# A change to a kernel

A Trainium2 kernel in Tile. Each change is traced through the code before it is run; then its result is given, and at the end why.

## The reference

~~~python
import numpy as np
def setup_inputs():
    batch, seq, dim, hidden = 16, 256, 512, 2048
    return {
        "x": np.random.randn(batch, seq, dim).astype(np.float32),
        "w1": np.random.randn(dim, hidden * 2).astype(np.float32),
        "w2": np.random.randn(hidden, dim).astype(np.float32),
    }
def reference(x: np.ndarray, w1: np.ndarray, w2: np.ndarray) -> np.ndarray:
    h = x @ w1
    gate, value = np.split(h, 2, axis=-1)
    h = np.maximum(gate, 0) * value
    return (h @ w2).astype(np.float32)
import numpy as _np_drawn
_drawn = setup_inputs
def setup_inputs():
    _np_drawn.random.seed(210056761)
    return _drawn()
~~~

## The kernel

This version passes the check below.

~~~python
from contextlib import ExitStack
import concourse.bass as bass
import concourse.tile as tile
from concourse import bass_utils, mybir
from concourse._compat import with_exitstack
from concourse.masks import make_identity
dt = mybir.dt
F32, F32R, F16 = dt.float32, dt.float32r, dt.float16
ADD, SUB = mybir.AluOpType.add, mybir.AluOpType.subtract
MAX, MULT = mybir.AluOpType.max, mybir.AluOpType.mult
LE, GE, LT, ABS_MAX = (getattr(mybir.AluOpType, n) for n in ("is_le", "is_ge", "is_lt", "abs_max"))
COPY, SQUARE = mybir.ActivationFunctionType.Copy, mybir.ActivationFunctionType.Square
ENG = mybir.EngineType
P = 128
TH = 512
PERIOD = 7
NWARM = 10
NFILL = 8
NPLAIN = 2
HIGH, LOW = 512.0, 32.0
GS = 2.0 ** -19
SLOT = {"P1": 0, "P5": 1, "P2": 3, "P6": 4, "P3": 5, "P7": 9, "P4": 13}
HALF = 256
NHC = 8
@with_exitstack
def kernel_body(ctx: ExitStack, tc: tile.TileContext, x, w1, w2, out):
    nc = tc.nc
    x2 = x.flatten_outer_dims()
    out2 = out.flatten_outer_dims()
    flagpool = ctx.enter_context(tc.tile_pool(name="flagpool", bufs=1))
    flag = flagpool.tile([1, 1], dt.int32, name="flag")
    with ExitStack() as fast:
        unfit = fast_way(fast, tc, x2, w1, w2, out2, flag)
    with tc.If(unfit > 0):
        with ExitStack() as general:
            general_way(general, tc, x2, w1, w2, out2)
def general_way(ctx, tc, x2, w1, w2, out2):
    nc = tc.nc
    T, D = x2.shape
    H, DO = w2.shape
    NK, NH = D // P, H // P
    wp = ctx.enter_context(tc.tile_pool(name="g_w", bufs=1))
    xp = ctx.enter_context(tc.tile_pool(name="g_x", bufs=2))
    ps = ctx.enter_context(tc.tile_pool(name="g_ps", bufs=2, space=bass.MemoryType.PSUM))
    ident = wp.tile([P, P], F32, name="g_ident")
    make_identity(nc, ident)
    w1_sb = wp.tile([P, NK, 2 * H], F32R, name="g_w1")
    w2_sb = wp.tile([P, NH, DO], F32R, name="g_w2")
    for k in range(NK):
        for j in range(0, 2 * H, 1024):
            t = xp.tile([P, 1024], F32, name="g_t", tag="g_t")
            nc.sync.dma_start(out=t, in_=w1[k * P:(k + 1) * P, j:j + 1024])
            nc.vector.tensor_copy(out=w1_sb[:, k, j:j + 1024], in_=t)
    for h in range(NH):
        t = xp.tile([P, DO], F32, name="g_t", tag="g_t")
        nc.sync.dma_start(out=t, in_=w2[h * P:(h + 1) * P, :])
        nc.vector.tensor_copy(out=w2_sb[:, h], in_=t)
    for c in range(T // TH):
        xt = xp.tile([P, NK, TH], F32R, name="g_xt", tag="g_xt")
        for b in range(TH // P):
            t = xp.tile([P, D], F32, name="g_t", tag="g_t")
            nc.sync.dma_start(out=t, in_=x2[c * TH + b * P:c * TH + (b + 1) * P, :])
            for k in range(NK):
                p = ps.tile([P, TH], F32, name="g_p", tag="g_p")
                nc.tensor.transpose(p[:, :P], t[:, k * P:(k + 1) * P], ident)
                nc.vector.tensor_copy(out=xt[:, k, b * P:(b + 1) * P], in_=p[:, :P])
        g = xp.tile([P, NH, TH], F32R, name="g_g", tag="g_g", bufs=1)
        for h in range(NH):
            gate = ps.tile([P, TH], F32, name="g_p", tag="g_p")
            value = ps.tile([P, TH], F32, name="g_q", tag="g_q")
            for p, j in ((gate, h * P), (value, H + h * P)):
                for k in range(NK):
                    nc.tensor.matmul(p, w1_sb[:, k, j:j + P], xt[:, k, :], start=k == 0, stop=k == NK - 1)
            v = xp.tile([P, TH], F32, name="g_v", tag="g_v")
            nc.vector.tensor_copy(out=v, in_=value)
            nc.vector.scalar_tensor_tensor(out=g[:, h], in0=gate, scalar=0.0, in1=v, op0=MAX, op1=MULT)
        for b in range(TH // P):
            p = ps.tile([P, TH], F32, name="g_p", tag="g_p")
            for h in range(NH):
                nc.tensor.matmul(p[:, :DO], g[:, h, b * P:(b + 1) * P], w2_sb[:, h], start=h == 0, stop=h == NH - 1)
            o = xp.tile([P, DO], F32, name="g_o", tag="g_o")
            nc.vector.tensor_copy(out=o, in_=p[:, :DO])
            nc.sync.dma_start(out=out2[c * TH + b * P:c * TH + (b + 1) * P, :], in_=o)
def fast_way(ctx, tc, x2, w1, w2, out2, flag):
    nc = tc.nc
    T, D = x2.shape
    _, J = w1.shape
    H, DO = w2.shape
    SET = 2 * TH
    NS = T // SET
    NJ = H // P
    NP = NJ // 2
    NB = TH // P
    ctx.enter_context(tc.manual_schedule(engines={ENG.PE, ENG.DVE, ENG.Activation, ENG.Pool, ENG.SP}))
    wpool = ctx.enter_context(tc.tile_pool(name="wpool", bufs=1))
    xpool = ctx.enter_context(tc.tile_pool(name="xpool", bufs=1))
    gpool = ctx.enter_context(tc.tile_pool(name="gpool", bufs=1))
    tmp = ctx.enter_context(tc.tile_pool(name="tmp", bufs=4))
    dpool = ctx.enter_context(tc.tile_pool(name="dpool", bufs=1, space=bass.MemoryType.DRAM))
    psx = ctx.enter_context(tc.tile_pool(name="psx", bufs=3, space=bass.MemoryType.PSUM))
    psy = ctx.enter_context(tc.tile_pool(name="psy", bufs=3, space=bass.MemoryType.PSUM))
    psw = ctx.enter_context(tc.tile_pool(name="psw", bufs=2, space=bass.MemoryType.PSUM))
    w1_v = w1.rearrange("(e p) (g j) -> p e g j", p=P, g=2)
    w2_v = w2.rearrange("(hc p) n -> p hc n", p=P)
    x_v = x2.rearrange("(s b p) d -> s p b d", p=P, b=2 * NB)
    out_v = out2.rearrange("(s h b p) n -> s h b p n", p=P, b=NB, h=2)
    wr = [wpool.tile([P, 4, 2, 2 * P], F16, name=f"wr{i}") for i in range(NP)]
    wt = [wpool.tile([P, 4, 2, 2 * P], F16, name=f"wt{i}") for i in range(NP)]
    w2_sb = wpool.tile([P, NJ, DO], F16, name="w2_sb")
    v_t = {n: wpool.tile([P, NHC, HALF], F16, name=f"v_{n}") for n in ("T1", "T2", "T3", "T4")}
    x16 = {s: dpool.tile([SET, D], F16, name=f"x16_{s}") for s in range(1, NS)}
    NX = 2 * 2 * NB * NS
    NW = NX + 2 * NP
    st = wpool.tile([P, NW + NJ // 2], F32, name="st")
    W = {"B11": lambda i: wr[i][:, 0:2, 0], "B21": lambda i: wr[i][:, 2:4, 0],
         "B12": lambda i: wr[i][:, 0:2, 1], "B22": lambda i: wr[i][:, 2:4, 1],
         "T1": lambda i: wt[i][:, 0], "T2": lambda i: wt[i][:, 1],
         "T3": lambda i: wt[i][:, 2], "T4": lambda i: wt[i][:, 3]}
    V = {"B11": w2_sb[:, :NHC, :HALF], "B12": w2_sb[:, :NHC, HALF:], "B21": w2_sb[:, NHC:, :HALF], "B22": w2_sb[:, NHC:, HALF:],
         **{n: t for n, t in v_t.items()}}
    def turned(op):
        for n, i0, i1, o in (("T1", "B12", "B11", SUB), ("T2", "B22", "T1", SUB), ("T3", "B22", "B12", SUB),
                             ("T4", "B21", "T2", SUB)):
            op(n, i0, i1, o)
    def w1_ops(i):
        turned(lambda n, a, b, o: nc.gpsimd.tensor_tensor(W[n](i), W[a](i), W[b](i), op=o))
    def w2_ops():
        turned(lambda n, a, b, o: nc.gpsimd.tensor_tensor(V[n], V[a], V[b], op=o))
    warm = tmp.tile([P, 2, TH], F32, name="warm", tag="tmp")
    warm_b = warm.rearrange("p a t -> p (a t)").bitcast(F16)
    nc.vector.memset(warm[:, 0], 0.0)
    ident = wpool.tile([P, P], F16, name="ident")
    def idle(n):
        for _ in range(n):
            t = psy.tile([P, TH], F32, name="Y", tag="Y")
            nc.tensor.matmul(t, warm_b[:, :P], warm_b[:, :TH], start=True, stop=True)
    def x_tiles():
        o = {f"A{h}": xpool.tile([P, 4, TH], F16, name=f"x_A{h}") for h in (1, 2)}
        for h in (1, 2):
            for k in (1, 2):
                o[f"A{h}{k}"] = o[f"A{h}"][:, 2 * k - 2:2 * k]
        for n in ("S1", "S2", "S3", "S4"):
            o[n] = xpool.tile([P, 2, TH], F16, name=f"x_{n}")
        return o
    SUMS = (("S1", "A21", "A22", ADD), ("S2", "S1", "A11", SUB), ("S4", "A12", "S2", SUB), ("S3", "A11", "A21", SUB))
    def x_sums(o):
        for n, i0, i1, op in SUMS:
            yield nc.vector.tensor_tensor(o[n], o[i0], o[i1], op=op)
    def look(t, at, of):
        sq = tmp.tile([P, 1024], F16, name="sq", tag="sq", bufs=1)
        sq = sq[:, :of] if len(t.shape) == 2 else sq[:, :of].rearrange("p (a b) -> p a b", a=t.shape[1])
        nc.scalar.activation(sq, t, SQUARE, scale=(P / of) ** 0.5, accum_out=st[:, at:at + 1])
    WX = {"P1": ("B11", "A11"), "P2": ("B21", "A12"), "P3": ("B22", "S4"), "P4": ("T4", "A22"),
          "P5": ("T1", "S1"), "P6": ("T2", "S2"), "P7": ("T3", "S3")}
    class Block:
        def __init__(self, xo, g, jb):
            self.xo, self.g, self.jb = xo, g, jb
        def mm(self, name, ps, fresh):
            wn, xn = WX[name]
            js = slice(self.jb % 2 * P, self.jb % 2 * P + P)
            for b in range(2):
                nc.tensor.matmul(ps, W[wn](self.jb // 2)[:, b, js], self.xo[xn][:, b, :],
                                 start=fresh and b == 0, stop=b == 1, skip_group_check=True)
        def P1(self):
            self.X = psx.tile([P, TH], F32, name="X", tag="X")
            self.mm("P1", self.X, True)
            self.Y = psy.tile([P, TH], F32, name="Y", tag="Y")
            nc.scalar.copy(out=self.Y, in_=self.X)
        def P5(self):
            self.W = psw.tile([P, TH], F32, name="W", tag="W")
            self.mm("P5", self.W, True)
            pu = tmp.tile([P, 2, TH], F32, name="pu", tag="tmp")
            self.p5, self.u2 = pu[:, 0], pu[:, 1]
            nc.scalar.activation(self.p5, self.W, COPY, scale=GS)
        def P2(self):
            self.mm("P2", self.X, False)
        def P6(self):
            self.mm("P6", self.Y, False)
            nc.scalar.activation(self.u2, self.Y, COPY, scale=GS)
        def P3(self):
            self.mm("P3", self.W, False)
            cc = tmp.tile([P, 2, TH], F32, name="cc", tag="tmp")
            self.c12, self.c22 = cc[:, 0], cc[:, 1]
            nc.vector.scalar_tensor_tensor(out=self.c12, in0=self.W, scalar=GS, in1=self.u2, op0=MULT, op1=ADD)
            nc.vector.scalar_tensor_tensor(out=self.g[:, self.jb, :TH], in0=self.X, scalar=0.0,
                                           in1=self.c12, op0=MAX, op1=MULT)
        def P7(self):
            self.mm("P7", self.Y, False)
            nc.vector.scalar_tensor_tensor(out=self.c22, in0=self.Y, scalar=GS, in1=self.p5, op0=MULT, op1=ADD)
        def P4(self):
            self.mm("P4", self.Y, False)
            nc.vector.scalar_tensor_tensor(out=self.g[:, self.jb, TH:], in0=self.Y, scalar=0.0,
                                           in1=self.c22, op0=MAX, op1=MULT)
    class Plain:
        def __init__(self, g, jb):
            self.g, self.jb = g, jb
        def products(self, h, a1, a2):
            js = slice(self.jb % 2 * P, self.jb % 2 * P + P)
            X = psx.tile([P, TH], F32, name="X", tag="X")
            Wt = psw.tile([P, TH], F32, name="W", tag="W")
            for a, gate, value in ((a1, "B11", "B12"), (a2, "B21", "B22")):
                for ps, wn in ((X, gate), (Wt, value)):
                    for b in range(2):
                        nc.tensor.matmul(ps, W[wn](self.jb // 2)[:, b, js], a[:, b, :], start=a is a1 and b == 0,
                                         stop=a is a2 and b == 1)
            v = tmp.tile([P, 2, TH], F32, name="v", tag="tmp")[:, 0]
            nc.scalar.activation(v, Wt, COPY, scale=GS)
            nc.vector.scalar_tensor_tensor(out=self.g[:, self.jb, h * TH:(h + 1) * TH], in0=X, scalar=0.0,
                                           in1=v, op0=MAX, op1=MULT)
    def g_ops(g, gs):
        q = {"A11": g[:, :NHC, :TH], "A12": g[:, NHC:, :TH], "A21": g[:, :NHC, TH:], "A22": g[:, NHC:, TH:]}
        return {**q, **gs}
    def g_sum(eng, go, n, h0, h1):
        for m, i0, i1, op in SUMS:
            if m == n:
                eng.tensor_tensor(go[n][:, h0:h1], go[i0][:, h0:h1], go[i1][:, h0:h1], op=op)
    def mm2_stream(s, go):
        last = s == NS - 1
        S = {}
        def mm(name, b, ps, fresh):
            vn, gn = WX[name]
            for k in range(NHC):
                nc.tensor.matmul(ps, go[gn][:, k, b * P:(b + 1) * P], V[vn][:, k, :], start=fresh and k == 0,
                                 stop=k == NHC - 1, skip_group_check=True)
                if k < NHC - 1:
                    yield
        def take(pool, nm):
            return pool.tile([P, TH], F32, name=nm, tag=nm)[:, :HALF]
        def step(name, b):
            d = S.setdefault(b, {})
            if name == "P1":
                d["X"] = take(psx, "X")
                yield from mm("P1", b, d["X"], True)
                d["Y"] = take(psy, "Y")
                nc.scalar.copy(out=d["Y"], in_=d["X"])
            elif name == "P5":
                d["W"] = take(psw, "W")
                yield from mm("P5", b, d["W"], True)
                d["pu"] = tmp.tile([P, 2, TH], F32, name="pv", tag="tmp")[:, :, :HALF]
                nc.scalar.activation(d["pu"][:, 0], d["W"], COPY, scale=1 / GS)
            elif name == "P2":
                yield from mm("P2", b, d["X"], False)
                d["o1"] = tmp.tile([P, DO], F32, name="o", tag="o", bufs=4)
                nc.scalar.activation(d["o1"][:, :HALF], d["X"], COPY, scale=1 / GS)
            elif name == "P6":
                yield from mm("P6", b, d["Y"], False)
                nc.scalar.activation(d["pu"][:, 1], d["Y"], COPY, scale=1 / GS)
            elif name == "P3":
                yield from mm("P3", b, d["W"], False)
                nc.vector.scalar_tensor_tensor(out=d["o1"][:, HALF:], in0=d["W"], scalar=1 / GS, in1=d["pu"][:, 1],
                                               op0=MULT, op1=ADD)
                nc.sync.dma_start(out=out_v[s, 0, b], in_=d["o1"])
            elif name == "P7":
                yield from mm("P7", b, d["Y"], False)
                d["o2"] = tmp.tile([P, DO], F32, name="o", tag="o", bufs=4)
                nc.vector.scalar_tensor_tensor(out=d["o2"][:, HALF:], in0=d["Y"], scalar=1 / GS, in1=d["pu"][:, 0],
                                               op0=MULT, op1=ADD)
                if last and b == NB - 1:
                    nc.sync.dma_start(out=out_v[s, 1, b, :, HALF:], in_=d["o2"][:, HALF:])
            else:
                yield from mm("P4", b, d["Y"], False)
                if last and b == NB - 1:
                    m = HALF // 2
                    nc.scalar.activation(d["o2"][:, :m], d["Y"][:, :m], COPY, scale=1 / GS)
                    nc.scalar.dma_start(out=out_v[s, 1, b, :, :m], in_=d["o2"][:, :m])
                    nc.vector.tensor_scalar(out=d["o2"][:, m:HALF], in0=d["Y"][:, m:], scalar1=1 / GS, scalar2=None,
                                            op0=MULT)
                    nc.sync.dma_start(out=out_v[s, 1, b, :, m:HALF], in_=d["o2"][:, m:HALF])
                else:
                    nc.scalar.activation(d["o2"][:, :HALF], d["Y"], COPY, scale=1 / GS)
                    nc.sync.dma_start(out=out_v[s, 1, b], in_=d["o2"])
            yield
        for b in range(0, NB, 2):
            for name in ("P1", "P2", "P5", "P6", "P3", "P7", "P4"):
                for c in (b, b + 1):
                    yield from step(name, c)
    MM2 = 7 * NB * NHC
    def advance(stream, n):
        for _ in range(n):
            if stream is None or next(stream, 0) == 0:
                return
    def fetch_w1(i):
        for g in range(2):
            nc.gpsimd.dma_start(out=wr[i][:, :, g], in_=w1_v[:, :, g, i * 2 * P:(i + 1) * 2 * P])
    def g_tiles():
        g = gpool.tile([P, NJ, SET], F16, name="g")
        gs = {n: gpool.tile([P, NHC, TH], F16, name=f"g_{n}") for n in ("S1", "S2", "S3", "S4")}
        return g, g_ops(g, gs)
    g, go = g_tiles()
    xn = go["S1"]
    def turn_first(o, h):
        for b in range(NB):
            pool, nm = (psx, "X") if b % 2 else (psw, "W")
            ps = pool.tile([P, 4, P], F16, name=nm, tag=nm)
            for e in range(4):
                nc.tensor.transpose(ps[:, e], xn[:, h * NB + b, e * P:(e + 1) * P], ident)
            copy = nc.scalar.copy if b % 2 else nc.vector.tensor_copy
            copy(out=o[f"A{h + 1}"][:, :, b * P:(b + 1) * P], in_=ps)
    for b in range(0, NB, 2):
        nc.gpsimd.dma_start(out=xn[:, b:b + 2], in_=x_v[0, :, b:b + 2])
    fetch_w1(0)
    make_identity(nc, ident)
    nc.gpsimd.dma_start(out=xn[:, NB:], in_=x_v[0, :, NB:])
    for i in range(1, 6):
        fetch_w1(i)
    xo = x_tiles()
    plain = [Plain(g, jb) for jb in range(NPLAIN)]
    idle(NWARM)
    turn_first(xo, 0)
    idle(NFILL)
    for p in plain:
        p.products(0, xo["A11"], xo["A12"])
    turn_first(xo, 1)
    sums = x_sums(xo)
    next(sums)
    plain[0].products(1, xo["A21"], xo["A22"])
    next(sums)
    plain[1].products(1, xo["A21"], xo["A22"])
    for _ in sums:
        pass
    def look_x(s, i):
        b = i // 2 if s == 0 else i // 2 % NB
        look(xn[:, b, i % 2 * 256:i % 2 * 256 + 256], 4 * NB * s + i, 256)
    def fetch_rows(s, h):
        t = xpool.tile([P, NB, D], F16, name="xn")
        nc.sync.dma_start(out=t, in_=x16[s][h * TH:(h + 1) * TH].rearrange("(b p) d -> p b d", p=P))
        return t
    def look_w1(i):
        look(wr[i // 2][:, :, i % 2], NX + i, 1024)
    def look_w2(i):
        look(w2_sb[:, 2 * i:2 * i + 2].rearrange("p h n -> p (h n)"), NW + i, 1024)
    def judge():
        n = st.shape[1]
        ok = wpool.tile([P, n], F32, name="ok")
        fit = wpool.tile([P, 2], F16, name="fit")
        nc.vector.tensor_scalar(out=ok, in0=st, scalar1=HIGH, scalar2=None, op0=LE)
        nc.vector.scalar_tensor_tensor(out=ok, in0=st, scalar=LOW, in1=ok, op0=GE, op1=MULT)
        nc.vector.memset(fit, 1.0)
        with nc.allow_low_precision("whole numbers below 2048"):
            nc.vector.tensor_reduce(out=fit[:, :1], in_=ok, axis=mybir.AxisListType.X, op=ADD)
        LOOKS[3, 14] = [lambda: count(fit, P * n)]
    def count(fit, n):
        ps = psx.tile([P, TH], F32, name="X", tag="X")
        nc.tensor.matmul(ps[:1, :1], fit[:, :1], fit[:, 1:], start=True, stop=True)
        nc.vector.tensor_scalar(out=flag, in0=ps[:1, :1], scalar1=n - 0.5, scalar2=None, op0=LT)
    LOOKS = {}
    def at_block(s, jb, f):
        LOOKS.setdefault((s, jb), []).append(f)
    for s in range(NS):
        for i in range(4 * NB):
            at_block(s, (4 if s == 0 else i // (2 * NB)) + i // 2, lambda s=s, i=i: look_x(s, i))
    for i in range(2 * NP):
        at_block(1 + i // NP, 8 + i % NP, lambda i=i: look_w1(i))
    for i in range(NJ // 2):
        at_block(3, 1 + i, lambda i=i: look_w2(i))
    at_block(3, 13, judge)
    def fetch_more(i):
        if i < NP:
            fetch_w1(i)
            return
        i -= NP
        if i < 4:
            nc.gpsimd.dma_start(out=w2_sb[:, 4 * i:4 * i + 4, :], in_=w2_v[:, 4 * i:4 * i + 4, :])
        elif i < 4 + NS - 1:
            s = i - 3
            nc.gpsimd.dma_start(out=x16[s], in_=x2[s * SET:(s + 1) * SET, :])
    prev = None
    TAIL = 8
    BY_DVE = 2
    queued = 6
    for s in range(NS):
        if s:
            g, go = g_tiles()
        first = NPLAIN if s == 0 else 0
        blocks = {jb: Block(xo, g, jb) for jb in range(first, NJ)}
        plan = {jb * PERIOD + at: (jb, n) for jb in blocks for n, at in SLOT.items()}
        last = NJ * PERIOD
        stream = mm2_stream(s, go)
        if s == 0:
            w1_ops(1)
        for at in range(first * PERIOD, last + PERIOD):
            if at in plan:
                jb, n = plan[at]
                if s == 0 and n == "P5" and jb % 2 == 0:
                    for _ in range(3):
                        fetch_more(queued)
                        queued += 1
                    if jb // 2 + 1 < NP:
                        w1_ops(jb // 2 + 1)
                    else:
                        w2_ops()
                        w1_ops(0)
                getattr(blocks[jb], n)()
                if n == "P1" and s and jb == 4:
                    xn = fetch_rows(s, 1)
                if n == "P6":
                    for f in LOOKS.get((s, jb), ()):
                        f()
                if n == "P4" and s:
                    if jb < NHC:
                        g_sum(nc.gpsimd, go, "S3", jb, jb + 1)
                    elif jb < NJ - BY_DVE:
                        for m in ("S1", "S2", "S4"):
                            g_sum(nc.gpsimd, go, m, jb - NHC, jb - NHC + 1)
            elif at >= last:
                advance(stream, 4)
            else:
                advance(prev, 4)
        if s == 0:
            for m in ("S1", "S2", "S4", "S3"):
                for h in (0, NHC // 2):
                    g_sum(nc.vector, go, m, h, h + NHC // 2)
        else:
            for m in ("S1", "S2", "S4"):
                g_sum(nc.vector, go, m, NHC - BY_DVE, NHC)
        done = 20
        if s + 1 < NS:
            xo = x_tiles()
            for h in range(2):
                for k in range(2):
                    nc.sync.dma_start_transpose(out=xo[f"A{h + 1}{k + 1}"],
                                                in_=x16[s + 1][h * TH:(h + 1) * TH, k * 256:k * 256 + 256])
            xn = fetch_rows(s + 1, 0)
            advance(stream, 100)
            for _ in x_sums(xo):
                pass
            advance(stream, MM2 - TAIL - 100 - done)
        else:
            unfit = nc.values_load(flag[0:1, 0:1], min_val=0, max_val=1,
                                   skip_runtime_bounds_check_because="a comparison wrote it")
            advance(stream, MM2)
        prev = stream
    return unfit
_INS = ['x', 'w1', 'w2']
_OUTS = [((16, 256, 512), 'float32')]
def kernel(**inputs):
    import numpy as _np
    import concourse.bacc as _bacc
    import concourse.tile as _tile
    from concourse import mybir as _mybir
    from concourse.bass_utils import run_bass_kernel_spmd as _run
    nc = _bacc.Bacc("TRN2", target_bir_lowering=False, num_devices=1)
    arrays, args = {}, []
    for name in _INS:
        a = _np.ascontiguousarray(inputs[name])
        if a.dtype.kind in "iu":
            a = a.astype(_np.int64)
        arrays[f"in_{name}_dram"] = a
        args.append(nc.dram_tensor(f"in_{name}_dram", a.shape, _mybir.dt.from_np(a.dtype), kind="ExternalInput").ap())
    for i, (shape, dtype) in enumerate(_OUTS):
        dt = _mybir.dt.from_np(_np.dtype(dtype))
        args.append(nc.dram_tensor(f"out_{i}_dram", shape, dt, kind="ExternalOutput").ap())
    with _tile.TileContext(nc) as tc:
        kernel_body(tc, *args)
    r = _run(nc, [arrays], core_ids=[0])
    got = tuple(r.results[0][f"out_{i}_dram"] for i in range(len(_OUTS)))
    return got[0]
~~~

## The check

Each version is built for the chip and then run in the instruction-level simulator with its race detector on. The run must end, and the outputs must be finite and agree with the reference within bounds. A version can fail by a data race, a semaphore race, a deadlock, NaN or inf, wrong values, a read of memory that it has not written, or a refusal by the build. The simulator fills memory that was never written with NaN and refuses most reads of bytes that still belong to an earlier tile. Tile gives a tile its slot at its first write; tiles of one tag take their slots in the order in which the code first writes them, while other ready work may be reordered; a deadlock over slots is found when the kernel is built.

## Change 1, to the kernel above

~~~diff
--- before.py
+++ after.py
@@ -14,9 +14,9 @@
 P = 128
 TH = 512
 PERIOD = 7
-NWARM = 10
-NFILL = 8
-NPLAIN = 2
+NWARM = 7
+NFILL = 4
+NPLAIN = 4
 HIGH, LOW = 512.0, 32.0
 GS = 2.0 ** -19
 SLOT = {"P1": 0, "P5": 1, "P2": 3, "P6": 4, "P3": 5, "P7": 9, "P4": 13}
@@ -31,7 +31,7 @@
     flag = flagpool.tile([1, 1], dt.int32, name="flag")
     with ExitStack() as fast:
         unfit = fast_way(fast, tc, x2, w1, w2, out2, flag)
-    with tc.If(unfit > 0):
+    with tc.If(unfit > 0, preferred_fallthrough_block=False):
         with ExitStack() as general:
             general_way(general, tc, x2, w1, w2, out2)
 def general_way(ctx, tc, x2, w1, w2, out2):
@@ -104,32 +104,42 @@
     w2_v = w2.rearrange("(hc p) n -> p hc n", p=P)
     x_v = x2.rearrange("(s b p) d -> s p b d", p=P, b=2 * NB)
     out_v = out2.rearrange("(s h b p) n -> s h b p n", p=P, b=NB, h=2)
-    wr = [wpool.tile([P, 4, 2, 2 * P], F16, name=f"wr{i}") for i in range(NP)]
-    wt = [wpool.tile([P, 4, 2, 2 * P], F16, name=f"wt{i}") for i in range(NP)]
+    CHUNKS = ((0, 2), (2, 2), (4, 2), (6, 2), (8, 4), (12, 4))
+    place = {jb + i: (c, i) for c, (jb, n) in enumerate(CHUNKS) for i in range(n)}
+    wr = [wpool.tile([P, 4, 2, n * P], F16, name=f"wr{c}") for c, (_, n) in enumerate(CHUNKS)]
+    wt = [wpool.tile([P, 4, 2, n * P], F16, name=f"wt{c}") for c, (_, n) in enumerate(CHUNKS)]
     w2_sb = wpool.tile([P, NJ, DO], F16, name="w2_sb")
     v_t = {n: wpool.tile([P, NHC, HALF], F16, name=f"v_{n}") for n in ("T1", "T2", "T3", "T4")}
     x16 = {s: dpool.tile([SET, D], F16, name=f"x16_{s}") for s in range(1, NS)}
     NX = 2 * 2 * NB * NS
     NW = NX + 2 * NP
     st = wpool.tile([P, NW + NJ // 2], F32, name="st")
-    W = {"B11": lambda i: wr[i][:, 0:2, 0], "B21": lambda i: wr[i][:, 2:4, 0],
-         "B12": lambda i: wr[i][:, 0:2, 1], "B22": lambda i: wr[i][:, 2:4, 1],
-         "T1": lambda i: wt[i][:, 0], "T2": lambda i: wt[i][:, 1],
-         "T3": lambda i: wt[i][:, 2], "T4": lambda i: wt[i][:, 3]}
+    def W(name, jb, n=1):
+        c, i = place[jb]
+        raw = {"B11": (0, 0), "B21": (2, 0), "B12": (0, 1), "B22": (2, 1)}
+        js = slice(i * P, (i + n) * P)
+        if name in raw:
+            e, g = raw[name]
+            return wr[c][:, e:e + 2, g, js]
+        return wt[c][:, int(name[1]) - 1, :, js]
     V = {"B11": w2_sb[:, :NHC, :HALF], "B12": w2_sb[:, :NHC, HALF:], "B21": w2_sb[:, NHC:, :HALF], "B22": w2_sb[:, NHC:, HALF:],
          **{n: t for n, t in v_t.items()}}
+    TURNS = (("T1", "B12", "B11", SUB), ("T2", "B22", "T1", SUB), ("T3", "B22", "B12", SUB), ("T4", "B21", "T2", SUB))
     def turned(op):
-        for n, i0, i1, o in (("T1", "B12", "B11", SUB), ("T2", "B22", "T1", SUB), ("T3", "B22", "B12", SUB),
-                             ("T4", "B21", "T2", SUB)):
-            op(n, i0, i1, o)
-    def w1_ops(i):
-        turned(lambda n, a, b, o: nc.gpsimd.tensor_tensor(W[n](i), W[a](i), W[b](i), op=o))
-    def w2_ops():
-        turned(lambda n, a, b, o: nc.gpsimd.tensor_tensor(V[n], V[a], V[b], op=o))
+        for t in TURNS:
+            op(*t)
+    def w1_ops(eng, jb, n):
+        turned(lambda m, a, b, o: eng.tensor_tensor(W(m, jb, n), W(a, jb, n), W(b, jb, n), op=o))
+    def w2_op(eng, name, n=1):
+        for m, a, b, o in TURNS:
+            if m == name:
+                for h in range(0, NHC, NHC // n):
+                    hs = slice(h, h + NHC // n)
+                    eng.tensor_tensor(V[m][:, hs], V[a][:, hs], V[b][:, hs], op=o)
     warm = tmp.tile([P, 2, TH], F32, name="warm", tag="tmp")
     warm_b = warm.rearrange("p a t -> p (a t)").bitcast(F16)
     nc.vector.memset(warm[:, 0], 0.0)
-    ident = wpool.tile([P, P], F16, name="ident")
+    ident = {t: wpool.tile([P, P], t, name=f"ident{k}") for k, t in enumerate((F32, F16))}
     def idle(n):
         for _ in range(n):
             t = psy.tile([P, TH], F32, name="Y", tag="Y")
@@ -143,9 +153,6 @@
             o[n] = xpool.tile([P, 2, TH], F16, name=f"x_{n}")
         return o
     SUMS = (("S1", "A21", "A22", ADD), ("S2", "S1", "A11", SUB), ("S4", "A12", "S2", SUB), ("S3", "A11", "A21", SUB))
-    def x_sums(o):
-        for n, i0, i1, op in SUMS:
-            yield nc.vector.tensor_tensor(o[n], o[i0], o[i1], op=op)
     def look(t, at, of):
         sq = tmp.tile([P, 1024], F16, name="sq", tag="sq", bufs=1)
         sq = sq[:, :of] if len(t.shape) == 2 else sq[:, :of].rearrange("p (a b) -> p a b", a=t.shape[1])
@@ -157,9 +164,8 @@
             self.xo, self.g, self.jb = xo, g, jb
         def mm(self, name, ps, fresh):
             wn, xn = WX[name]
-            js = slice(self.jb % 2 * P, self.jb % 2 * P + P)
             for b in range(2):
-                nc.tensor.matmul(ps, W[wn](self.jb // 2)[:, b, js], self.xo[xn][:, b, :],
+                nc.tensor.matmul(ps, W(wn, self.jb)[:, b], self.xo[xn][:, b, :],
                                  start=fresh and b == 0, stop=b == 1, skip_group_check=True)
         def P1(self):
             self.X = psx.tile([P, TH], F32, name="X", tag="X")
@@ -194,18 +200,21 @@
     class Plain:
         def __init__(self, g, jb):
             self.g, self.jb = g, jb
-        def products(self, h, a1, a2):
-            js = slice(self.jb % 2 * P, self.jb % 2 * P + P)
-            X = psx.tile([P, TH], F32, name="X", tag="X")
-            Wt = psw.tile([P, TH], F32, name="W", tag="W")
-            for a, gate, value in ((a1, "B11", "B12"), (a2, "B21", "B22")):
-                for ps, wn in ((X, gate), (Wt, value)):
-                    for b in range(2):
-                        nc.tensor.matmul(ps, W[wn](self.jb // 2)[:, b, js], a[:, b, :], start=a is a1 and b == 0,
-                                         stop=a is a2 and b == 1)
+        def open_x(self):
+            self.X = psx.tile([P, TH], F32, name="X", tag="X")
+        def open_w(self):
+            self.W = psw.tile([P, TH], F32, name="W", tag="W")
+        def mm(self, side, a, q, n=1):
+            ts = slice(q * 256, (q + n) * 256)
+            ps = self.W if side else self.X
+            for e in range(4):
+                name = (("B11", "B21"), ("B12", "B22"))[side][e // 2]
+                nc.tensor.matmul(ps[:, ts], W(name, self.jb)[:, e % 2], a[:, e, ts], start=e == 0, stop=e == 3,
+                                 skip_group_check=True)
+        def close(self, h):
             v = tmp.tile([P, 2, TH], F32, name="v", tag="tmp")[:, 0]
-            nc.scalar.activation(v, Wt, COPY, scale=GS)
-            nc.vector.scalar_tensor_tensor(out=self.g[:, self.jb, h * TH:(h + 1) * TH], in0=X, scalar=0.0,
+            nc.scalar.activation(v, self.W, COPY, scale=GS)
+            nc.vector.scalar_tensor_tensor(out=self.g[:, self.jb, h * TH:(h + 1) * TH], in0=self.X, scalar=0.0,
                                            in1=v, op0=MAX, op1=MULT)
     def g_ops(g, gs):
         q = {"A11": g[:, :NHC, :TH], "A12": g[:, NHC:, :TH], "A21": g[:, :NHC, TH:], "A22": g[:, NHC:, TH:]}
@@ -214,6 +223,7 @@
         for m, i0, i1, op in SUMS:
             if m == n:
                 eng.tensor_tensor(go[n][:, h0:h1], go[i0][:, h0:h1], go[i1][:, h0:h1], op=op)
+    BESIDE = {}
     def mm2_stream(s, go):
         last = s == NS - 1
         S = {}
@@ -263,72 +273,129 @@
                     m = HALF // 2
                     nc.scalar.activation(d["o2"][:, :m], d["Y"][:, :m], COPY, scale=1 / GS)
                     nc.scalar.dma_start(out=out_v[s, 1, b, :, :m], in_=d["o2"][:, :m])
-                    nc.vector.tensor_scalar(out=d["o2"][:, m:HALF], in0=d["Y"][:, m:], scalar1=1 / GS, scalar2=None,
-                                            op0=MULT)
-                    nc.sync.dma_start(out=out_v[s, 1, b, :, m:HALF], in_=d["o2"][:, m:HALF])
+                    o3 = tmp.tile([P, DO], F32, name="o", tag="o", bufs=4)[:, :m]
+                    nc.vector.tensor_scalar(out=o3, in0=d["Y"][:, m:], scalar1=1 / GS, scalar2=None, op0=MULT)
+                    nc.sync.dma_start(out=out_v[s, 1, b, :, m:HALF], in_=o3)
                 else:
                     nc.scalar.activation(d["o2"][:, :HALF], d["Y"], COPY, scale=1 / GS)
                     nc.sync.dma_start(out=out_v[s, 1, b], in_=d["o2"])
             yield
-        for b in range(0, NB, 2):
-            for name in ("P1", "P2", "P5", "P6", "P3", "P7", "P4"):
-                for c in (b, b + 1):
-                    yield from step(name, c)
+        order = [("P1", 0), ("P1", 1), ("P1", 2), ("P2", 0), ("P2", 1), ("P2", 2)]
+        order += [(n, b) for n in ("P5", "P6", "P3", "P7", "P4") for b in (0, 1)]
+        order += [("P1", 3), ("P5", 2), ("P2", 3), ("P5", 3)]
+        order += [(n, b) for n in ("P6", "P3", "P7", "P4") for b in (2, 3)]
+        for i, (n, b) in enumerate(order):
+            for f in BESIDE.get((s, i), ()):
+                f()
+            yield from step(n, b)
     MM2 = 7 * NB * NHC
     def advance(stream, n):
         for _ in range(n):
             if stream is None or next(stream, 0) == 0:
                 return
-    def fetch_w1(i):
-        for g in range(2):
-            nc.gpsimd.dma_start(out=wr[i][:, :, g], in_=w1_v[:, :, g, i * 2 * P:(i + 1) * 2 * P])
+    def fetch_w1(c, g):
+        jb, n = CHUNKS[c]
+        nc.gpsimd.dma_start(out=wr[c][:, :, g], in_=w1_v[:, :, g, jb * P:(jb + n) * P])
+    def fetch_w2(i):
+        nc.gpsimd.dma_start(out=w2_sb[:, 4 * i:4 * i + 4, :], in_=w2_v[:, 4 * i:4 * i + 4, :])
+    def cast_x(s):
+        nc.gpsimd.dma_start(out=x16[s], in_=x2[s * SET:(s + 1) * SET, :])
     def g_tiles():
         g = gpool.tile([P, NJ, SET], F16, name="g")
         gs = {n: gpool.tile([P, NHC, TH], F16, name=f"g_{n}") for n in ("S1", "S2", "S3", "S4")}
         return g, g_ops(g, gs)
     g, go = g_tiles()
-    xn = go["S1"]
-    def turn_first(o, h):
-        for b in range(NB):
-            pool, nm = (psx, "X") if b % 2 else (psw, "W")
-            ps = pool.tile([P, 4, P], F16, name=nm, tag=nm)
+    xf = go["S1"].rearrange("p a t -> p (a t)").bitcast(F32).rearrange("p (b d) -> p b d", b=NB)
+    xh = go["S2"][:, :NB]
+    wl = g[:, NJ - 4:].rearrange("p a t -> p (a t)").bitcast(F32).rearrange("p (e g j) -> p e g j", e=4, g=2)
+    def turn_pair(o, b0):
+        for b in (b0, b0 + 1):
+            ps = psw.tile([P, 4, P], F32, name="W", tag="W")
             for e in range(4):
-                nc.tensor.transpose(ps[:, e], xn[:, h * NB + b, e * P:(e + 1) * P], ident)
+                nc.tensor.transpose(ps[:, e], xf[:, b, e * P:(e + 1) * P], ident[F32])
             copy = nc.scalar.copy if b % 2 else nc.vector.tensor_copy
-            copy(out=o[f"A{h + 1}"][:, :, b * P:(b + 1) * P], in_=ps)
-    for b in range(0, NB, 2):
-        nc.gpsimd.dma_start(out=xn[:, b:b + 2], in_=x_v[0, :, b:b + 2])
-    fetch_w1(0)
-    make_identity(nc, ident)
-    nc.gpsimd.dma_start(out=xn[:, NB:], in_=x_v[0, :, NB:])
-    for i in range(1, 6):
-        fetch_w1(i)
+            copy(out=o["A1"][:, :, b * P:(b + 1) * P], in_=ps)
+    def turn_half(o, b0, copy):
+        ps = psx.tile([P, 4, 2, P], F16, name="X", tag="X")
+        for b in range(2):
+            for e in range(4):
+                nc.tensor.transpose(ps[:, e, b], xh[:, b0 + b, e * P:(e + 1) * P], ident[F16])
+        copy(out=o["A2"][:, :, b0 * P:(b0 + 2) * P], in_=ps.rearrange("p e b t -> p e (b t)"))
+    def cast_w(g_):
+        nc.scalar.copy(out=wr[0][:, :2, g_], in_=wl[:, :2, g_])
+        nc.vector.tensor_copy(out=wr[0][:, 2:, g_], in_=wl[:, 2:, g_])
+    rows = {}
+    def look_x(s, i):
+        b = i // 2
+        t = rows[s, b // 2][:, b % 2] if s else (xf, xh)[b // NB][:, b % NB]
+        look(t[:, i % 2 * 256:i % 2 * 256 + 256], 4 * NB * s + i, 256)
+    for b in (0, 2):
+        nc.sync.dma_start(out=xf[:, b:b + 2], in_=x_v[0, :, b:b + 2])
+    for g_ in range(2):
+        nc.scalar.dma_start(out=wl[:, :, g_], in_=w1_v[:, :, g_, :2 * P])
+    fetch_w1(1, 0)
+    make_identity(nc, ident[F32])
+    fetch_w1(1, 1)
+    nc.gpsimd.dma_start(out=xh[:, :2], in_=x_v[0, :, NB:NB + 2])
+    make_identity(nc, ident[F16])
+    nc.gpsimd.dma_start(out=xh[:, 2:], in_=x_v[0, :, NB + 2:])
+    for c in range(2, len(CHUNKS)):
+        for g_ in range(2):
+            fetch_w1(c, g_)
     xo = x_tiles()
     plain = [Plain(g, jb) for jb in range(NPLAIN)]
     idle(NWARM)
-    turn_first(xo, 0)
+    cast_w(0)
+    turn_pair(xo, 0)
     idle(NFILL)
+    plain[0].open_x()
+    plain[1].open_x()
+    for p in plain[:2]:
+        p.mm(0, xo["A1"], 0)
+    cast_w(1)
+    turn_pair(xo, 2)
+    for p in plain[:2]:
+        p.open_w()
+        p.mm(1, xo["A1"], 0)
+    for p in plain[:2]:
+        p.mm(0, xo["A1"], 1)
+        p.mm(1, xo["A1"], 1)
+        p.close(0)
+    for p in plain[2:]:
+        p.open_x()
+        p.open_w()
+        p.mm(0, xo["A1"], 0, 2)
+        p.mm(1, xo["A1"], 0, 2)
+        p.close(0)
+        if p is plain[2]:
+            turn_half(xo, 0, nc.vector.tensor_copy)
+    turn_half(xo, 2, nc.scalar.copy)
+    sums = list(SUMS)
+    def x_sum(o):
+        n, i0, i1, op = sums.pop(0)
+        nc.vector.tensor_tensor(o[n], o[i0], o[i1], op=op)
     for p in plain:
-        p.products(0, xo["A11"], xo["A12"])
-    turn_first(xo, 1)
-    sums = x_sums(xo)
-    next(sums)
-    plain[0].products(1, xo["A21"], xo["A22"])
-    next(sums)
-    plain[1].products(1, xo["A21"], xo["A22"])
-    for _ in sums:
-        pass
-    def look_x(s, i):
-        b = i // 2 if s == 0 else i // 2 % NB
-        look(xn[:, b, i % 2 * 256:i % 2 * 256 + 256], 4 * NB * s + i, 256)
-    def fetch_rows(s, h):
-        t = xpool.tile([P, NB, D], F16, name="xn")
-        nc.sync.dma_start(out=t, in_=x16[s][h * TH:(h + 1) * TH].rearrange("(b p) d -> p b d", p=P))
-        return t
+        p.open_x()
+        p.open_w()
+        if p is plain[0]:
+            for q in range(2):
+                p.mm(0, xo["A2"], q)
+                p.mm(1, xo["A2"], q)
+        else:
+            p.mm(0, xo["A2"], 0, 2)
+            p.mm(1, xo["A2"], 0, 2)
+        x_sum(xo)
+        if p is not plain[-1]:
+            p.close(1)
+        look_x(0, p.jb)
     def look_w1(i):
-        look(wr[i // 2][:, :, i % 2], NX + i, 1024)
+        c, o = place[i // 2 * 2]
+        look(wr[c][:, :, i % 2, o * P:(o + 2) * P], NX + i, 1024)
     def look_w2(i):
         look(w2_sb[:, 2 * i:2 * i + 2].rearrange("p h n -> p (h n)"), NW + i, 1024)
+    def fetch_rows(s, q):
+        rows[s, q] = xpool.tile([P, 2, D], F16, name=f"xn{q % 2}")
+        nc.sync.dma_start(out=rows[s, q], in_=x16[s][q * 256:(q + 1) * 256].rearrange("(b p) d -> p b d", p=P))
     def judge():
         n = st.shape[1]
         ok = wpool.tile([P, n], F32, name="ok")
@@ -338,36 +405,29 @@
         nc.vector.memset(fit, 1.0)
         with nc.allow_low_precision("whole numbers below 2048"):
             nc.vector.tensor_reduce(out=fit[:, :1], in_=ok, axis=mybir.AxisListType.X, op=ADD)
-        LOOKS[3, 14] = [lambda: count(fit, P * n)]
+        BESIDE[NS - 1, 12] = [lambda: count(fit, P * n)]
     def count(fit, n):
-        ps = psx.tile([P, TH], F32, name="X", tag="X")
+        ps = psw.tile([P, TH], F32, name="W", tag="W")
         nc.tensor.matmul(ps[:1, :1], fit[:, :1], fit[:, 1:], start=True, stop=True)
-        nc.vector.tensor_scalar(out=flag, in0=ps[:1, :1], scalar1=n - 0.5, scalar2=None, op0=LT)
+        BESIDE[NS - 1, 14] = [lambda: nc.vector.tensor_scalar(out=flag, in0=ps[:1, :1], scalar1=n - 0.5, scalar2=None,
+                                                             op0=LT)]
     LOOKS = {}
-    def at_block(s, jb, f):
-        LOOKS.setdefault((s, jb), []).append(f)
     for s in range(NS):
         for i in range(4 * NB):
-            at_block(s, (4 if s == 0 else i // (2 * NB)) + i // 2, lambda s=s, i=i: look_x(s, i))
-    for i in range(2 * NP):
-        at_block(1 + i // NP, 8 + i % NP, lambda i=i: look_w1(i))
-    for i in range(NJ // 2):
-        at_block(3, 1 + i, lambda i=i: look_w2(i))
-    at_block(3, 13, judge)
-    def fetch_more(i):
-        if i < NP:
-            fetch_w1(i)
-            return
-        i -= NP
-        if i < 4:
-            nc.gpsimd.dma_start(out=w2_sb[:, 4 * i:4 * i + 4, :], in_=w2_v[:, 4 * i:4 * i + 4, :])
-        elif i < 4 + NS - 1:
-            s = i - 3
-            nc.gpsimd.dma_start(out=x16[s], in_=x2[s * SET:(s + 1) * SET, :])
+            if s or i >= NPLAIN:
+                LOOKS[s, i] = [lambda s=s, i=i: look_x(s, i)]
+    LOOKS[0, NPLAIN].insert(0, lambda: plain[-1].close(1))
+    for s in range(NS - 1):
+        for i in range(8):
+            f = (lambda i=i + 8 * s: look_w1(i)) if s < 2 else (lambda i=i: look_w2(i))
+            BESIDE[s, 7 + 2 * i] = [f]
+    BESIDE[NS - 1, 6] = [judge]
+    verdict = []
+    BESIDE[NS - 1, 18] = [lambda: verdict.append(nc.values_load(
+        flag[0:1, 0:1], min_val=0, max_val=1, skip_runtime_bounds_check_because="a comparison wrote it"))]
     prev = None
     TAIL = 8
     BY_DVE = 2
-    queued = 6
     for s in range(NS):
         if s:
             g, go = g_tiles()
@@ -377,23 +437,28 @@
         last = NJ * PERIOD
         stream = mm2_stream(s, go)
         if s == 0:
-            w1_ops(1)
+            w1_ops(nc.gpsimd, 4, 2)
+            fetch_w2(0)
+            fetch_w2(1)
+            w1_ops(nc.gpsimd, 6, 2)
+            fetch_w2(2)
+            fetch_w2(3)
+            w1_ops(nc.gpsimd, 8, 2)
+            for c in range(1, NS):
+                cast_x(c)
+            w1_ops(nc.gpsimd, 10, 2)
+            w1_ops(nc.gpsimd, 12, 4)
+            for m in ("T1", "T2", "T3"):
+                w2_op(nc.gpsimd, m)
         for at in range(first * PERIOD, last + PERIOD):
             if at in plan:
                 jb, n = plan[at]
-                if s == 0 and n == "P5" and jb % 2 == 0:
-                    for _ in range(3):
-                        fetch_more(queued)
-                        queued += 1
-                    if jb // 2 + 1 < NP:
-                        w1_ops(jb // 2 + 1)
-                    else:
-                        w2_ops()
-                        w1_ops(0)
+                if n == "P1" and s and jb in (4, 8):
+                    fetch_rows(s, 1 + jb // 4)
+                if n == "P1" and s == 0 and jb in (10, 12, 14):
+                    g_sum(nc.gpsimd, go, "S3", jb - 10, jb - 8)
                 getattr(blocks[jb], n)()
-                if n == "P1" and s and jb == 4:
-                    xn = fetch_rows(s, 1)
-                if n == "P6":
+                if n == "P5":
                     for f in LOOKS.get((s, jb), ()):
                         f()
                 if n == "P4" and s:
@@ -407,7 +472,9 @@
             else:
                 advance(prev, 4)
         if s == 0:
-            for m in ("S1", "S2", "S4", "S3"):
+            g_sum(nc.gpsimd, go, "S3", 6, 8)
+            w2_op(nc.gpsimd, "T4")
+            for m in ("S1", "S2", "S4"):
                 for h in (0, NHC // 2):
                     g_sum(nc.vector, go, m, h, h + NHC // 2)
         else:
@@ -420,17 +487,20 @@
                 for k in range(2):
                     nc.sync.dma_start_transpose(out=xo[f"A{h + 1}{k + 1}"],
                                                 in_=x16[s + 1][h * TH:(h + 1) * TH, k * 256:k * 256 + 256])
-            xn = fetch_rows(s + 1, 0)
+            for q in range(2):
+                fetch_rows(s + 1, q)
             advance(stream, 100)
-            for _ in x_sums(xo):
-                pass
+            sums = list(SUMS)
+            for _ in SUMS:
+                x_sum(xo)
+            if s == 0:
+                w1_ops(nc.vector, 0, 2)
+                w1_ops(nc.vector, 2, 2)
             advance(stream, MM2 - TAIL - 100 - done)
         else:
-            unfit = nc.values_load(flag[0:1, 0:1], min_val=0, max_val=1,
-                                   skip_runtime_bounds_check_because="a comparison wrote it")
             advance(stream, MM2)
         prev = stream
-    return unfit
+    return verdict[0]
 _INS = ['x', 'w1', 'w2']
 _OUTS = [((16, 256, 512), 'float32')]
 def kernel(**inputs):
~~~

### Trace

1. The hunks in order.
 - Constants: NWARM 7, NFILL 4, NPLAIN 4; `tc.If` gains `preferred_fallthrough_block=False`.
 - `wr`/`wt` become six chunks (four of 2 blocks, two of 4); `W` becomes a function; `w1_ops`, `w2_op` take an engine; `ident` becomes a dict of F32 and F16.
 - `Plain` is split into `open_x`, `open_w`, `mm`, `close`, with half-bank accumulation groups.
 - `mm2_stream`: new `order`, `BESIDE` hooks, and `o3` of tag "o".
 - The start: `xf`, `xh`, `wl` alias g_S1, g_S2 and g; `turn_pair`, `turn_half`, `cast_w`.
 - `rows`, with tags xn0/xn1; looks on P5; judge, count and values_load inside the last stream.
 - Main loop: Pool order, S3 sums, `w1_ops` for jb 0..3 on the Vector engine after set 0.

2. Aliases. g_S1 is [P,8,512] F16, 4096 elements, 2048 F32, viewed as (4,512): fits D=512. `wl = g[:, 12:]` is 4×1024 F16, 2048 F32, viewed (4,2,256): fits `w1_v[:, :, g_, :256]`, [P,4,256]. `xh` is g_S2[:, :4], [P,4,512]. The `.rearrange("p a t -> p (a t)")` on `g[:, 12:]` is contiguous. Sync and scalar queues carry F32 to F32 here, no cast; the casting ones (`fetch_w1`, `xh`) are on gpsimd, as the Trainium skill's DMA page demands.

3. Does anything overwrite `xf`, `xh` or `wl` before its last read? g[:,12..15] is written by Block 12 onward, after `cast_w` in code. g_S1, g_S2 are written by `g_sum(nc.vector, go, "S1"...)` after the block loop; `look_x(0,i)` runs at P5 of jb=i for i 4..15 and in the Plain loop for 0..3. All reads precede the writes in code, and dependencies are tracked by bytes of the one tile. S3 written early by Pool at jb 10,12,14 goes to g_S3, unaliased.

4. The S3 sum at P1 of jb 10: `g_sum(gpsimd, go, "S3", 0, 2)` reads A11 = g[:,0:2,:TH] and A21 = g[:,0:2,TH:]. Plain 0, 1 close(1) wrote the latter. At jb 14: columns 4..6, blocks 4,5 done. After the loop: 6..8. All of 0..8 covered. Plain 3's close(1) comes from `LOOKS[0, NPLAIN].insert(0, ...)`, at block 4's P5; LOOKS[0,4] exists since i=4 ≥ NPLAIN. It reads g columns 3 at jb 12 trip (2..4), after.

5. PSUM slots: psx 3, psy 3, psw 2, eight banks. X at the start: plain0 X, plain1 X, then plain2 X, `turn_half(0)` X, plain3 X, `turn_half(2)`. Every one has a reader. W: `turn_pair(0)` takes two W, `turn_pair(2)` two more, freed by the copies to A1; then plain0 W, plain1 W. Plain2 open_w needs plain0's W, released by its close, earlier in code. With manual scheduling the PE order is the code order: `p.mm(0, A1, 0)` for plain 0, 1 needs only A1 columns 0..255, written by `turn_pair(xo, 0)`. Plain 1's X opens before plain 0 closes: three X slots, fine.
 Second half: plain0..3 open X and W; plain3's W stays open until block 4's P5. At block 4: P1 takes X (plain3's X held). P5 takes W: the two W slots are plain2's (closed) and plain3's (open). Block 4's W takes plain2's slot. `getattr(...)` P5 runs first, then the close. Block 5's P5 needs W: plain3's, closed by then. No cycle.

6. Do the half-bank groups harm each other? In `mm`, `start=e == 0` for q=0 then q=1 into `ps[:, ts]` in one bank. Per the Trainium skill's PSUM page a `first_mm` clears the bits of the whole bank × quadrants, not the data. Group q=0 finishes (e=3) before q=1 starts, so the cleared bits of columns 0..255 meet no later accumulating matmul. For plain0 X: q=0 all four e, later q=1 all four. Each X and W is complete per quarter. Values stand.

7. Transposes. `turn_pair`: ps F32 [P,4,128], 2048 bytes, one bank; input F32 with F32 identity. `turn_half`: F16 [P,4,2,128] is 1024×2 = 2048 bytes, one bank; output `ps[:, e, b]` contiguous 128, even, aligned. The copy reads F16 from PSUM into A2[:, :, 256], shape [P,4,256]. Legal. `ps` on tag "X" with equal bytes.
 Is the identity written first? `make_identity(nc, ident[F32])` precedes. It was used in `general_way` with F32 already.

8. W1 chunks. Chunk 0 comes from `cast_w`, its source `wl` in [e,g,j]; `wr[0][:, :2, g_]` is [P,2,256] from `wl[:, :2, g_]`. B11 = (e 0..1, g 0). Plain 2,3 use chunk 1. Blocks 4.. use `wt[2]` from `w1_ops(gpsimd,4,2)`, emitted before the loop; 6, 8, 10, 12(4) cover 4..15: chunk 4 begins at 8, offsets (8,2), (10,2); `W(name, 10, 2)` gives c=4,i=2, slice 256..512. Blocks 0..3 in set 1 use wt[0], wt[1] by `w1_ops(nc.vector, 0, 2)` and (2,2), emitted at s==0's end before set 1's blocks. Good.
 W2: T1..T3 on Pool before the loop, T4 after; turn order T2 needs T1, T4 needs T2. mm2 of set 0 starts at `at >= last`, before T4 is emitted? `at` runs to last+PERIOD; `elif at >= last: advance(stream, 4)`. `at in plan` takes at=112 (P4 of jb 15 is 15·7+13=118), 114 (P7 is 105+9). So about five trips, 20 steps, all P1 of b=0..2 (24 steps). `done = 20` agrees: at 112,113,115,116,117 = 5 trips. P1 uses B11 and A11 only. T4 is read at P4, later. S2, S4, S1 likewise.

9. BESIDE indices: order has 6+10+4+8 = 28 entries. i = 7+2·i for i 0..7 gives 7..21. Hooks for s<3 hold look_w1(0..15) and look_w2(0..7). For s=3: 6 judge, 12 count, 14 flag, 18 values_load. All registered dynamically before reached: 12 set at 6, 14 set at 12.
 Streams of set s<3 run partly during set s+1: advance totals 20+100+(224-8-120=96)=216, remaining 8 in `advance(prev,4)`. So all hooks run by set s+1's start. All 448... MM2 = 7·4·8 = 224 agrees.
 Does judge read all `st`? Columns: NX = 64, NW = 80, plus 8 = 88. x: 16·4, w1: 16, w2: 8; all written before set 3's stream reaches index 6. `look_w1(i)` width: [P,4,256] = 1024 elements. Good. Last-set looks run at P5 of jb up to 15.

10. Slots inside the stream. Order: P1 0,1,2 takes X 0,1,2 and Y 0,1,2; six banks. X for b=0..2 freed by P2. P1 3 comes after P4 of 0, 1: Y of 0 freed; X freed at P2. W: P5 0,1, freed by P3; count's W at index 12. Count at index 12 takes the W freed by P3 of b=0 (index 10) and is freed by the flag write at 14, before P5 of b=2 and 3 (17, 19).
 Tag "o", 4 slots: o1 for b=0,1,2, then o2 of 0; o2 of 1 reuses o1 of 0, already stored at index 10; o1 of 3 (18) reuses o1 of 1 (11); o2 of 2 and o2 of 3 reuse o2 of 0 and 1; `o3` reuses o1 of 2, stored at its P3. Every predecessor's last reader is earlier in code.
 While block 15 ends, Y holds block 15's, b=0 and b=1: three.

11. Accumulation onto Y: P1 copies X to Y on the Scalar engine and P6 adds without `first_mm`, so the bits must be set. `idle` runs 7+4 = 11 full-bank matmuls over three Y slots, so all three are set, and psy never receives another `start=True`. The cleared bits from count, transposes and half groups lie in X and W banks, whose next user starts fresh.

12. Space, as the growth lands close. wr 32 + wt 32 + w2 16 + v 16 + x 16 + xn 4 + g 32 + gs 32 + tmp 16 + o 8 + sq 2 = 206 KiB = 210944 bytes. Add idents 512+256, st 352, ok 352, fit 32, flag 32: 212480, against about 212,800. It fits by about 350 bytes.

13. `rows`: xn0/xn1 are refetched at jb 4 and 8. Looks 0..3 use rows 0, 4..7 rows 1, 8..11 rows 2, 12..15 rows 3; the refetch of a slot always follows its last look in code, and the look at jb 8 follows that block's P1.

14. values_load at index 18 reads `flag`, written at index 14; the writer waits only on count and judge, which sit earlier on PE and DVE, so no engine waits on itself. `verdict[0]` is filled before return. Whether `tc.If` takes the new keyword is not in the printed lines.

15. Weighing: the riskiest accesses are the aliases in g and the two groups in one bank; the former are closed by program order on the same tile, the latter by finishing q=0's four matmuls before q=1's `start`. No fault was found; the forecast is a pass, the thin space margin and the new keyword being the remaining doubts.

Verdict before the run: it passes the check (chance of passing: 83 in 100).

### Result

The version passed the check. It also gave the right result on a Trainium2 chip.

## Why change 1 passed

A near version deadlocked:

~~~text
DeadlockException: Deadlock detected!
Tile W_3260 (needed by I-3261, InstMatmult from kernel.py::411) is waiting for a slot of tag 'W' (without tag= or offset=, a tile's tag is its name) of pool 'psw' (bufs=2); all of that tag's slots are held by W_3220, W_3231.
If the tiles on a line above must be live at the same time, raise bufs= for their tag or give some of them another tag.
  line 523, in kernel: with _tile.TileContext(nc) as tc:
~~~

From that version to this one:

~~~diff
--- before.py
+++ after.py
@@ -406,9 +406,9 @@
         with nc.allow_low_precision("whole numbers below 2048"):
             nc.vector.tensor_reduce(out=fit[:, :1], in_=ok, axis=mybir.AxisListType.X, op=ADD)
-        BESIDE[NS - 1, 10] = [lambda: count(fit, P * n)]
+        BESIDE[NS - 1, 12] = [lambda: count(fit, P * n)]
     def count(fit, n):
         ps = psw.tile([P, TH], F32, name="W", tag="W")
         nc.tensor.matmul(ps[:1, :1], fit[:, :1], fit[:, 1:], start=True, stop=True)
-        BESIDE[NS - 1, 13] = [lambda: nc.vector.tensor_scalar(out=flag, in0=ps[:1, :1], scalar1=n - 0.5, scalar2=None,
+        BESIDE[NS - 1, 14] = [lambda: nc.vector.tensor_scalar(out=flag, in0=ps[:1, :1], scalar1=n - 0.5, scalar2=None,
                                                              op0=LT)]
     LOOKS = {}
@@ -424,5 +424,5 @@
     BESIDE[NS - 1, 6] = [judge]
     verdict = []
-    BESIDE[NS - 1, 17] = [lambda: verdict.append(nc.values_load(
+    BESIDE[NS - 1, 18] = [lambda: verdict.append(nc.values_load(
         flag[0:1, 0:1], min_val=0, max_val=1, skip_runtime_bounds_check_because="a comparison wrote it"))]
     prev = None
~~~

The place that could most easily break is `count`, which takes a third user of the two W slots (`psw`, `bufs=2`) inside the last stream. In `order`, P5 of b=0 and b=1 stand at 6 and 7 and take both. Each W lives until its P3, at 10 and 11, where a matmul accumulates into it and the Vector engine reads it.

With `BESIDE[NS - 1, 10]`, `count` ran before P3 of b=0. Its matmul needed a slot that only P3 frees, and P3's matmuls come later on the manually scheduled PE. The message reports this cycle: `W_3260` waits while "all of that tag's slots are held by W_3220, W_3231". The message places the waiting InstMatmult at `kernel.py::411`, which by the hunk header is the matmul of `count`. The two held tiles are those of b=0 and b=1, the last two W tiles that the code writes before it.

`BESIDE[NS - 1, 12]` puts `count` after both P3 steps. The flag write at 14 reads its tile before P5 of b=2 and b=3, at 17 and 19, ask for slots.

The rule comes from the message and the code: a tile needs a free slot at its first write, and here engines keep code order. The moves of the flag write from 13 to 14 and of its load from 17 to 18 were not run apart from that of `count`.

The trace in hindsight. Step 10 decided it: `count` at 12 takes the W freed by P3 of b=0 at 10 and is released at 14, before 17 and 19. The near version confirms that reasoning.

Step 9 is false in "All registered dynamically": only 12 and 14 are, while 6 and 18 are set before the loop. Step 8 is false in "takes at=112": of 112 to 118 the plan holds only 114 and 118, which is why its own count of five trips, 112 among them, is right. The space recount agrees: 212480 of about 212,800 bytes, about 350 spare.

Step 14 left the new `tc.If` keyword open; the build accepted it. The result also settles the thin space margin. Step 15 named the aliases and the half-bank groups as riskiest, not the slot that the near version lost. The W account covers the last stream, but the slots of tag "tmp" were not traced.

To carry over. When a change puts an extra tile of a full PSUM tag between steps of a manually ordered stream, check that the last reader of an older tile of that tag stands earlier in the order than the new tile's first write.
